# A change to a kernel

A Trainium2 kernel in raw Bass. Each change is traced through the code before it is run; then its result is given, and at the end why.

## The inputs

From the reference program:

~~~python
D_MODEL = 1024
BATCH = 1
SEQ = 1024
DEPTH = 2
DEC_BATCH = 1
DEC_SEQ = 32
PAST_LEN = 512
CHUNK = 64
N_A = DEPTH // 2
N_B = DEPTH - N_A
GLA_HEADS = 4
GLA_DK = D_MODEL // 2 // GLA_HEADS
GLA_DV = D_MODEL // GLA_HEADS
GLA_GATE_RANK = 16
GLA_TAU = 16.0
MLA_HEADS = 8
NOPE_DIM = 128
ROPE_DIM = 64
V_DIM = 128
Q_RANK = 512
KV_RANK = 256
ROPE_THETA = 10000.0
Q_BLOCK = 128
D_FF = 2816
CONV_W = 3
EPS = 1e-6
kernel_name = "yoco_gla_mla_convglu_stream_step"
_drawn_inputs = setup_inputs
def setup_inputs(seed: int = 0) -> dict:
    key = jax.random.key(seed)
    ks = iter(jax.random.split(key, 40))
    def nrm(shape, scale=1.0):
        return scale * jax.random.normal(next(ks), shape, jnp.float32)
    def gain(shape):
        return 1.0 + nrm(shape, 0.02)
    dk, dv = GLA_HEADS * GLA_DK, GLA_HEADS * GLA_DV
    return {
        "x_prompt": nrm((BATCH, SEQ, D_MODEL)),
        "x_sample": nrm((DEC_BATCH, DEC_SEQ, D_MODEL)),
        "state_gla": nrm((N_A, DEC_BATCH, GLA_HEADS, GLA_DK, GLA_DV)),
        "state_ffn_conv": nrm((DEPTH, DEC_BATCH, CONV_W - 1, D_FF)),
        "cache_mla_ckv": nrm((DEC_BATCH, PAST_LEN, KV_RANK)),
        "cache_mla_kpe": nrm((DEC_BATCH, PAST_LEN, ROPE_DIM)),
        "norm_mix": gain((DEPTH, D_MODEL)),
        "norm_ffn": gain((DEPTH, D_MODEL)),
        "w_ffn_in": nrm((DEPTH, D_MODEL, 2 * D_FF), D_MODEL ** -0.5),
        "ffn_conv_w": nrm((DEPTH, CONV_W, D_FF), CONV_W ** -0.5),
        "ffn_conv_b": nrm((DEPTH, D_FF), 0.02),
        "w_ffn_out": nrm((DEPTH, D_FF, D_MODEL), 0.5 * D_FF ** -0.5),
        "w_gla_in": nrm((N_A, D_MODEL, 2 * dk + 2 * dv), D_MODEL ** -0.5),
        "w_gla_a1": nrm((N_A, D_MODEL, GLA_GATE_RANK), D_MODEL ** -0.5),
        "w_gla_a2": nrm((N_A, GLA_GATE_RANK, dk), GLA_GATE_RANK ** -0.5),
        "b_gla_a": nrm((N_A, dk), 0.1),
        "gla_out_norm": gain((N_A, GLA_DV)),
        "w_gla_out": nrm((N_A, dv, D_MODEL), 0.5 * dv ** -0.5),
        "w_mla_dq": nrm((N_B, D_MODEL, Q_RANK), D_MODEL ** -0.5),
        "mla_q_norm": gain((N_B, Q_RANK)),
        "w_mla_uq": nrm((N_B, Q_RANK, MLA_HEADS * (NOPE_DIM + ROPE_DIM)), Q_RANK ** -0.5),
        "mla_qn_norm": gain((N_B, NOPE_DIM)),
        "mla_qp_norm": gain((N_B, ROPE_DIM)),
        "w_mla_out": nrm((N_B, MLA_HEADS * V_DIM, D_MODEL), 0.5 * (MLA_HEADS * V_DIM) ** -0.5),
        "kv_stream_norm": gain((D_MODEL,)),
        "w_mla_dkv": nrm((D_MODEL, KV_RANK + ROPE_DIM), D_MODEL ** -0.5),
        "mla_kv_norm": gain((KV_RANK,)),
        "w_mla_ukv": nrm((KV_RANK, MLA_HEADS * (NOPE_DIM + V_DIM)), KV_RANK ** -0.5),
        "mla_kn_norm": gain((NOPE_DIM,)),
        "mla_kp_norm": gain((ROPE_DIM,)),
    }
def setup_inputs(seed=0):
    import zlib
    import numpy as np
    out = dict(_drawn_inputs(seed))
    spreads = {}
    factors = {'cache_mla_kpe': 3.42,
     'ffn_conv_b': 6.778,
     'gla_out_norm': 8.0,
     'mla_q_norm': 8.0,
     'mla_qn_norm': 8.0,
     'mla_qp_norm': 30.233,
     'kv_stream_norm': 2.774,
     'mla_kv_norm': 3.056,
     'mla_kn_norm': 8.0,
     'mla_kp_norm': 9.134}
    for name, (base, spread) in spreads.items():
        noise = np.random.default_rng([zlib.crc32(name.encode()), seed]).standard_normal(out[name].shape)
        drawn = base * np.exp(spread * noise) if base else spread * noise
        out[name] = __import__('jax').numpy.asarray(drawn.astype(out[name].dtype))
    for name, factor in factors.items():
        out[name] = (out[name] * factor).astype(out[name].dtype)
    return out
~~~

## The kernel

This version passes the check below. Parts that the changes do not touch are left out, as marked.

~~~python
from contextlib import ExitStack
import numpy as np
import concourse.bass as bass
from concourse import mybir
F32 = mybir.dt.float32
F32R = mybir.dt.float32r
U32 = mybir.dt.uint32
ALU = mybir.AluOpType
ACT = mybir.ActivationFunctionType
AX = mybir.AxisListType
P = 128
D = 1024
KD = D // P
SEQ, DEC, PAST = 1024, 32, 512
T = SEQ + DEC
# ... lines 16 to 18 left out
GH, DK, DV, GRANK = 4, 128, 256, 16
# ... lines 20 to 23 left out
MH, NOPE, ROPE, QR, KVR = 8, 128, 64, 512, 256
NKEY = SEQ + PAST + DEC
# ... lines 26 to 28 left out
SCALE = float(NOPE + ROPE) ** -0.5
MASKED = -1e30
FF = 2816
NF = FF // P
# ... lines 33 to 43 left out
TOK = [(t * P, P) for t in range(NG)] + [(SEQ, DEC)]
R_MIX, R_FFN, R_KVS, R_GON, R_BA, R_QN, R_KVN, R_KN, R_QNN, R_QP, R_KP = \
# ... lines 46 to 48 left out
def constants():
# ... lines 50 to 61 left out
    pos = np.concatenate([np.arange(SEQ), PAST + np.arange(DEC)]).astype(np.float32)
# ... lines 63 to 67 left out
def build(nc, A, O):
    ctx = ExitStack()
    with ctx:
# ... lines 71 to 82 left out
        R = W + 4 * WC
        SM = R + 18272
# ... lines 85 to 88 left out
        par = at("par", [P, 4, P], SM + 3 * P + 448)
# ... lines 90 to 132 left out
        fg = [at(f"fg{i}", [P, T + 8], 6144 + i * (T + 8)) for i in range(2)]
        fc = at("fc", [P, T], R + 16896)
        sm = [at(f"sm{i}", [P, 2 + DEC], R + 16896 + T + i * (DEC + 8)) for i in range(2)]
        HB = HK * TH
        hflat = at("hflat", [P, 2 * KD * TH + KD * TH], R + HB)
        T_AT = {"T3": (R, R + HB), "T4": (R + 7 * HB, R + 2 * HB),
                "T1": (R + 6 * HB, R + 3 * HB), "T2": (R + 5 * HB, R + 4 * HB)}
# ... lines 140 to 147 left out
        GA_AT = [T_AT[n] for n in ("T2", "T2", "T1")]
# ... lines 149 to 222 left out
        SECOND = {"prod": ("z_mm", 12), "snap": ("z_ln", 24), "t_hi": ("b_exp", GH), "s_hi": ("o_root", NCH * GH),
                  "summed": ("z_min", 12), "t_sum": ("z_log", 12), "s_sum": ("z_scan", 12), "t_lo_dve": ("qb", GH),
# ... lines 225 to 230 left out
        def S(name):
            name = SECOND[name][0] if name in SECOND else name
            if name not in sems:
                sems[name] = ctx.enter_context(nc.semaphore(name))
            return sems[name]
        def apart(dve):
            dve.memset(scrap[:, :], 0.0)
        def chunk(c0, it=None, pairs=0):
            dyn = 0 if it is None else it * (2 * pairs)
            half = 0 if it is None else it * pairs
# ... lines 241 to 285 left out
        PIECES = [(0, 0, TC, 0), (1, 0, TC, TC), (2, 0, SEQ - 2 * TC, 2 * TC), (2, SEQ - 2 * TC, DEC, SEQ + 2)]
# ... lines 287 to 301 left out
        def norm_add_pool(pool, n, j, k):
# ... lines 303 to 309 left out
            pool.tensor_tensor(total, sq_row(n, ring_row(q, 0)) if k == 1 else total, sq_row(n, ring_row(q, k)),
                               ALU.add).then_inc(S("sq_added"), 1)
        def norm_act(act, n, m, blocks, split=None, first=0):
# ... lines 313 to 318 left out
            if split is not None:
# ... lines 320 to 335 left out
        def norm_root_act(act, n, j):
            act.wait_ge(S("sum_mm"), NCH * n + j + 1)
            root = ps[:, SUM_BANKS[j], 0:TC]
            act.activation(root, root, ACT.Ln, bias=epsc[:, 0:1], scale=1.0 / D).then_inc(S("norm_root"), 1)
            act.wait_ge(S("norm_root"), 2 * (NCH * n + j) + 1)
            act.activation(root, root, ACT.Exp, scale=-0.5).then_inc(S("norm_root"), 1)
# ... lines 342 to 353 left out
        def x_root_act(act, j):
            act.wait_ge(S("sum_mm"), j + 1)
            act.activation(ps[:, j, 0:TC], ps[:, j, 0:TC], ACT.Ln, bias=epsc[:, 0:1], scale=1.0 / D)\
               .then_inc(S("norm_root"), 1)
            act.wait_ge(S("norm_root"), 2 * j + 1)
            act.activation(ps[:, j, 0:TC], ps[:, j, 0:TC], ACT.Exp, scale=-0.5).then_inc(S("norm_root"), 1)
# ... lines 360 to 380 left out
        def norm_h_dve(dve, n, row, j, k):
# ... lines 382 to 384 left out
            if row is None:
                dve.tensor_tensor(h32[:, k, tc(j)], xT[:, k, tc(j)], root, ALU.mult).then_inc(S("h32"), 1)
                return
            dve.scalar_tensor_tensor(raw_row(n, j, k), like_raw(xT[:, k, tc(j)], n, j), par[:, 0, row + k:row + k + 1],
                                     like_raw(root, n, j), ALU.mult, ALU.mult).then_inc(S("h32"), 1)
# ... lines 390 to 399 left out
        def down_norm_dve(dve, before, n, m, row, banks, after=None, first=0):
            for i in range(first, KD * NCH):
# ... lines 402 to 407 left out
                if after is not None:
# ... lines 409 to 446 left out
        def down_pe(pe, c, before, a_hi, a_lo, bufs=None, ready=None, banks=C_BANKS,
# ... lines 448 to 452 left out
            for i in range(KD * NCH):
                m, j = tile_of(i, by_chunk)
                if ready is not None and m == 0:
# ... lines 456 to 462 left out
                if after is not None:
                    after(i)
        def down_add(dve, before, i, j, m, banks):
            dve.wait_ge(S("down_mm"), before + i + 1)
            dve.tensor_tensor(xT[:, m, tc(j)], xT[:, m, tc(j)], ps[:, banks[i % len(banks)], 0:TC], ALU.add)\
               .then_inc(S("down_added"), 1)
        def down_dve(dve, before, banks=C_BANKS, by_chunk=True):
# ... lines 470 to 495 left out
        ROWS = [m for pair in PAIRS for m in pair]
        LOADS = [("X11", 0), ("group", 0), ("X21", 0), ("T1", 0), ("T3", 0), ("T4", 0), ("X22", 0), ("T2", 0),
                 ("X11", 1), ("X21", 1), ("T2", 1), ("T1", 1), ("T3", 1), ("X22", 1), ("T4", 1), ("group", 1), ("group", 2)]
        LOW_DVE = [("X11", 0), ("X21", 0), ("T1", 0), ("T3", 0), ("X22", 0), ("T2", 0), ("T4", 0),
                   ("X11", 1), ("X21", 1), ("T2", 1), ("T1", 1), ("T3", 1), ("X22", 1), ("T4", 1)]
        LOW_POOL = [("group", 0), ("group", 1), ("group", 2)]
        PER = {"prod": (7, 7), "summed": (4, 7), "s_sum": (4, 4), "s_hi": (2, 4), "s_lo": (3, 4), "snap": (3, 0)}
        T_HIS, T_LOS, T_SUMS = 4 + len(LOADS), 4 + len(LOW_DVE), 4 + 4 * NT
        A_LOADS = len(LOADS)
        def cnt(name, layer, f, n):
            a, b = PER[name]
            return nth(name, layer * (a * NU + b * ND) + (a * (f - 1) if f < NF else a * NU + b * (f - NF)) + n)
# ... lines 508 to 513 left out
        def side(n, f):
            cols = slice(TH, TH + QB)
            if n == "S3" and f % 2:
                return fcr[:, QB:2 * QB], fc[:, 0:QB], fcr[:, 0:QB]
# ... lines 518 to 580 left out
        def sp_a_out(sp, layer, f):
            sp.wait_ge(S("glu"), NF * layer + f + 1)
# ... lines 583 to 586 left out
        def sp_block(sp, layer, name, part):
# ... lines 588 to 591 left out
            if name[0] == "T":
                sp.wait_ge(S("t_stored"), nth("t_stored", 16 * (NT * layer + 4 * part + 4)))
                src = A["s_t"][4 * part:4 * part + 4, :, ("T1", "T3", "T2", "T4").index(name), :].rearrange("q p t -> p q t")
# ... lines 595 to 619 left out
        def sp_ffn(sp, layer, c0, b0):
# ... lines 621 to 668 left out
            sp.wait_ge(S("conv"), NF * layer + NF - 1)
            sp_x_in(sp, layer, 2)
            sp_block(sp, layer, "T1", 0)
            sp.wait_ge(S("conv"), NF * (layer + 1))
            sp_x_in(sp, layer, 3)
            for name in ("T3", "T4", "X22"):
# ... lines 675 to 680 left out
            for f in range(NF, NF + ND):
                last = f == NF + ND - 1
                refill = f == NF + 3
                for n in range(1, 8):
                    if n in (2, 7) or refill or last and n in (3, 4):
                        prod(f, n)
                    if refill:
                        sp_block(sp, layer, ("X11", "X21", "T2", "T1", "T3", "X22", "T4")[n - 1], 1)
# ... lines 689 to 721 left out
        def pe_unit_ffn(pe, layer, c, f):
            slot = c[0]
            def w_in(n):
                return [v[:, n * QB:(n + 1) * QB] for v in (whi[slot], wlo[slot])]
            def w_extra(n):
                return [v[:, n * QB:(n + 1) * QB] for v in (s_hi[f % 2], s_lo[f % 2])]
            def x_part(k0, t0):
                return [lambda k, s, v=v: v[:, k0 + k, t0 + s * HH:t0 + (s + 1) * HH] for v in (hh, hl)]
            def t_part(n):
                return [lambda k, s, v=v: v[:, k, s * HH:(s + 1) * HH] for v in (t_hi[n], t_lo[n])]
            def p1():
                pe.wait_ge(S("w_lo"), c[1] + 1)
                if layer or f > 1:
                    pe.wait_ge(S("snap"), cnt("snap", layer, f, 0))
# ... lines 736 to 742 stand in the diff
            def p6():
                pe.wait_ge(S("s_lo"), cnt("s_lo", layer, f, 2 if f == 1 else 1))
                pe.wait_ge(S("snap"), cnt("snap", layer, f, 1))
                if f == 1:
                    pe.wait_ge(S("t_lo_dve"), nth("t_lo_dve", T_LOS * layer + 1))
                product(U_SUM, w_extra(0), t_part("T2"), True).then_inc(S("prod"), 1)
            def p5():
                pe.wait_ge(S("s_lo"), cnt("s_lo", layer, f, 3 if f == 1 else 2))
                if f == 1:
                    pe.wait_ge(S("t_lo_dve"), nth("t_lo_dve", T_LOS * layer + 2))
                else:
                    pe.wait_ge(S("summed"), cnt("summed", layer, f, 0))
                product(U_SIDE, w_in(2), t_part("T1")).then_inc(S("prod"), 1)
            def p7():
                pe.wait_ge(S("s_lo"), cnt("s_lo", layer, f, 3))
                pe.wait_ge(S("snap"), cnt("snap", layer, f, 2))
                if f == 1:
                    pe.wait_ge(S("t_lo_dve"), nth("t_lo_dve", T_LOS * layer + 3))
                product(U_SUM, w_extra(1), t_part("T3"), True).then_inc(S("prod"), 1)
            def p4():
                pe.wait_ge(S("summed"), cnt("summed", layer, f, 1))
                if f == 1:
                    pe.wait_ge(S("t_lo_dve"), nth("t_lo_dve", T_LOS * layer + 4))
# ... lines 766 to 772 stand in the diff
                    pe.wait_ge(S("summed"), cnt("summed", layer, f, 2))
                    product(U_SIDE, w_extra(2), x_part(HK, TH), True).then_inc(S("prod"), 1)
            products = {"P1": p1, "P2": p2, "P3": p3, "P4": p4, "P5": p5, "P6": p6, "P7": p7}
            for name in ORDER(f):
                products[name]()
        def pe_unit_down(pe, layer, c, f, b0):
            slot, first = c[0], (f - NF) % 4 == 0
            a, part = sum_bank(f), (f - NF) // 4
            def w_in(n):
                return [quarter(v, n, f) for v in (whi[slot], wlo[slot])]
            def w_extra(name):
                return [side(name, f)[i] for i in (0, 2)]
# ... lines 785 to 789 left out
            def p1():
                pe.wait_ge(S("w_lo"), c[1] + 1)
                low_ready("X11")
                if f > NF + 1:
                    pe.wait_ge(S("summed"), cnt("summed", layer, f - 2, 7))
                product(a, w_in(0), x_in("X11")).then_inc(S("prod"), 1)
            def p2():
# ... lines 797 to 799 left out
                else:
                    pe.wait_ge(S("summed"), cnt("summed", layer, f - 1, 7 if f == NF + 1 else 2))
                product(U_DOWN, w_in(1), x_in("X21")).then_inc(S("prod"), 1)
            def p6():
                low_ready("T2")
                pe.wait_ge(S("s_lo"), cnt("s_lo", layer, f, 1))
                pe.wait_ge(S("summed"), cnt("summed", layer, f, 1))
                product(a, w_extra("S2"), x_in("T2"), True).then_inc(S("prod"), 1)
            def p5():
                low_ready("T1")
                pe.wait_ge(S("s_lo"), cnt("s_lo", layer, f, 2))
                product(U_SIDE, w_in(2), x_in("T1")).then_inc(S("prod"), 1)
            def p7():
                low_ready("T3")
                pe.wait_ge(S("s_lo"), cnt("s_lo", layer, f, 3))
                pe.wait_ge(S("summed"), cnt("summed", layer, f, 4 if f == NF else 3))
                product(a, w_extra("S3"), x_in("T3"), True).then_inc(S("prod"), 1)
            def p3():
                low_ready("X22")
                pe.wait_ge(S("s_lo"), cnt("s_lo", layer, f, 4))
                pe.wait_ge(S("summed"), cnt("summed", layer, f, 3 if f == NF else 4))
                product(U_SIDE, w_extra("S4"), x_in("X22"), True).then_inc(S("prod"), 1)
            def p4():
                low_ready("T4")
                if f == NF:
                    pe.wait_ge(S("summed"), cnt("summed", layer, f, 2))
                    product(U_DOWN, w_in(3), x_in("T4")).then_inc(S("prod"), 1)
                else:
                    pe.wait_ge(S("summed"), cnt("summed", layer, f, 5))
# ... lines 829 to 832 left out
        def pe_down_first(pe, layer, c, before):
# ... lines 834 to 836 left out
            pe.wait_ge(S("snap"), cnt("snap", layer, NF, 0))
            for i in range(KD * NCH):
                m, j = ROWS[i // NCH], i % NCH
                if i == 2:
                    pe.wait_ge(S("summed"), cnt("summed", layer, NF, 0))
# ... lines 842 to 847 left out
        def pe_down_ffn(pe, layer, c, before, g, after=None, banks=C_BANKS):
# ... lines 849 to 851 left out
        def pe_ffn(pe, layer, c0, b0, n, m):
# ... lines 853 to 858 left out
            pe.wait_ge(S("summed"), cnt("summed", layer, NF + ND - 1, 6))
# ... lines 860 to 862 left out
        def act_ffn(act, layer, c0, m):
            st = par[:, 3, layer * 2 * NF:(layer + 1) * 2 * NF].rearrange("p (t f) -> p t f", t=2)
            def w_hi_in(f):
                slot, n, loads, _ = unit_chunk(c0, f)
                act.wait_ge(S(f"w_loaded{slot}"), 32 * loads)
                act.activation(whi[slot][:, 0:2 * QB], wraw[slot][:, 0:2 * QB], ACT.Copy).then_inc(S("w_hi"), 1)
            def w_hi_sums(f):
                slot = unit_chunk(c0, f)[0]
                act.wait_ge(S("s_sum"), cnt("s_sum", layer, f, 4))
                act.activation(s_hi[f % 2][:, :], s_raw[f % 2][:, :], ACT.Copy).then_inc(S("s_hi"), 1)
                act.activation(whi[slot][:, 2 * QB:], wraw[slot][:, 2 * QB:], ACT.Copy).then_inc(S("s_hi"), 1)
# ... lines 874 to 878 left out
            def gate_first():
                act.wait_ge(S("row_zeros"), layer + 1)
                act.wait_ge(S("gate_mm"), layer + 1)
                state_in(0)
                for j in range(NCH):
                    act.activation(fg[0][:, 2 + j * TC:2 + (j + 1) * TC], ps[:, A_BANKS[j], 0:TC], ACT.Copy)
                act.activation(sm[0][:, 2:2 + DEC], ps[:, A_BANKS[2], TC - DEC:TC], ACT.Copy).then_inc(S("gate_taken"), 1)
            def up_first():
                act.wait_ge(S("up_mm"), layer + 1)
                act.wait_ge(S("a_stored0"), nth("a_stored0", 16 * NFG * layer))
                act.activation(hf32[:, TH:TH + TC], ps[:, B_BANKS[0], 0:TC], ACT.Copy)
# ... lines 890 to 895 stand in the diff
                    act.wait_ge(S("row_zeros"), layer + 1)
                    act.wait_ge(S("conv"), NF * layer + f - 1)
                    state_in(f)
                if n == 2:
                    act.wait_ge(S(f"a_stored{f % 2}"), nth(f"a_stored{f % 2}", 16 * (NFG * layer + f // 2)))
                    if 3 <= f <= 2 * NT + 2:
                        q, last = (f - 3) // 2, 2 if f % 2 else 4
                        act.wait_ge(S("t_sum"), nth("t_sum", T_SUMS * layer + 4 + 4 * q + last))
                dst = a_rows(f)[:, 0, :] if n == 2 else fg[f % 2][:, 2 + n * TH:2 + (n + 1) * TH]
                if (f, n) == (2, 0):
                    dst = first_left
                act.activation(two_of(dst), two(U_SUM), ACT.Copy).then_inc(S("snap"), 1)
            def gelu(f):
                act.wait_ge(S("conv"), NF * layer + f + 1)
                act.activation(fc[:, :], fc[:, :], ACT.Gelu).then_inc(S("gelu"), 1)
# ... lines 911 to 925 left out
                sem, count = load_count(layer, LOADS.index(("group", g)))
                act.wait_ge(S(sem), nth(sem, count))
                act.activation(fahi[g][:, :, :], fa32[g][:, :, :], ACT.Copy).then_inc(S("t_hi"), 1)
            w_hi_in(1)
            w_hi_sums(1)
            t_high(1, "T1")
            gate_first()
            t_high(2, "T2")
            up_first()
            snap(1, 0)
            t_high(3, "T3")
# ... lines 937 to 954 stand in the diff
            a_high(0)
            snap(NF - 1, 2)
            block_hi("X21", 0)
            w_hi_in(NF)
            gelu(NF - 1)
            block_hi("T1", 0)
            side_hi(NF, "S2")
            w_hi_side(NF)
            side_hi(NF, "S3")
            side_hi(NF, "S4")
            for name in ("T3", "T4", "X22", "T2"):
                block_hi(name, 0)
            for f in range(NF + 1, NF + ND):
                w_hi_in(f)
                if f == NF + 4:
# ... lines 970 to 973 left out
                    block_hi("T1", 1)
                    w_hi_side(f)
                    block_hi("T3", 1)
# ... lines 977 to 989 left out
        def dve_ffn(dve, layer, c0, b0, m):
            cv = par[:, 1 + layer, :]
            def s_sums(f):
# ... lines 993 to 1005 left out
                if f == NF + 1:
                    dve.wait_ge(S("glu"), NF * (layer + 1))
                dve.tensor_tensor(s3, w[0], w[2], ALU.subtract).then_inc(S("s_sum"), 1)
                dve.wait_ge(S("s_sum"), cnt("s_sum", layer, f, 1))
                dve.tensor_tensor(w[2], w[2], w[3], ALU.add).then_inc(S("s_sum"), 1)
# ... lines 1011 to 1017 left out
            def pair_sum(q, name):
                f1, f2 = 2 * q + 1, 2 * q + 2
                n = ("T1", "T3", "T2", "T4").index(name)
                t1, t3, t2, t4 = [h32[:, k, TH:T] for k in range(HK)]
                k1, k2 = [[a_rows(f_)[:, b, :] for b in range(2)] for f_ in (f1, f2)]
                out, x, y = {"T1": (t1, k1[1], k1[0]), "T3": (t3, k2[1], k1[1]),
                             "T2": (t2, k2[1], t1), "T4": (t4, k2[0], t2)}[name]
                if name == "T1":
                    dve.wait_ge(S("t_stored"), nth("t_stored", 16 * (NT * layer + q)))
                    dve.wait_ge(S("glu"), NF * layer + f2 + 1)
                if name == "T4":
                    dve.wait_ge(S("t_sum"), nth("t_sum", T_SUMS * layer + 4 + 4 * q + 3))
                dve.tensor_tensor(out, x, y, ALU.subtract).then_inc(S("t_sum"), 1)
            def t_sum(name):
                x11, x21, x12, x22 = [t_raw[n] for n in ("T3", "T4", "T1", "T2")]
                if name == "T1":
# ... lines 1034 to 1040 left out
                elif name == "T3":
# ... lines 1042 to 1065 left out
            def gate_left(f):
                v = two_of(fg[f % 2][:, 2:2 + TH])
                dve.wait_ge(S("snap"), cnt("snap", layer, f, 1))
                dve.wait_ge(S("prod"), cnt("prod", layer, f, 2))
                if f == 2:
                    dve.wait_ge(S("conv"), NF * layer + 1)
                dve.tensor_tensor(v, two_of(first_left) if f == 2 else v, two(U_DOWN), ALU.add).then_inc(S("summed"), 1)
            def up_right(f):
                left, right = [two_of(a_rows(f)[:, n, :]) for n in range(2)]
                dve.wait_ge(S("snap"), cnt("snap", layer, f, 3))
                dve.tensor_tensor(right, left, two(U_SIDE), ALU.add).then_inc(S("summed"), 1)
            def up_left(f):
                left = two_of(a_rows(f)[:, 0, :])
                dve.wait_ge(S("prod"), cnt("prod", layer, f, ORDER(f).index("P4") + 1))
                dve.wait_ge(S("summed"), cnt("summed", layer, f, 3 if f == 1 else 2))
                dve.tensor_tensor(left, left, two(U_DOWN), ALU.add).then_inc(S("summed"), 1)
            def gate_right(f):
                v = two_of(fg[f % 2][:, 2 + TH:2 + T])
                if f == 1:
                    dve.wait_ge(S("snap"), cnt("snap", layer, f, 2))
                    dve.wait_ge(S("prod"), cnt("prod", layer, f, ORDER(f).index("P5") + 1))
                    dve.tensor_tensor(v, v, two(U_EARLY), ALU.add).then_inc(S("conv_step"), 1)
                    dve.wait_ge(S("conv_step"), STEPS(0))
                else:
                    dve.wait_ge(S("prod"), cnt("prod", layer, f, ORDER(f).index("P3") + 1))
                dve.tensor_tensor(v, v, two(U_SIDE), ALU.add).then_inc(S("summed"), 1)
            def STEPS(f):
                return 3 * (NF * layer + f) + layer + 1
            def conv(f, between=None):
                g, s_ = fg[f % 2], sm[f % 2]
# ... lines 1096 to 1110 stand in the diff
                for n, col in enumerate((SEQ, T)):
                    dve.tensor_copy(sv[:, n, :, f:f + 1], g[:, col:col + 2])
                if between is not None:
                    between()
                dve.wait_ge(S("conv_step"), steps + 2)
                dve.scalar_tensor_tensor(fc[:, 0:SEQ], g[:, 0:SEQ], cv[:, f:f + 1], fc[:, 0:SEQ], ALU.mult, ALU.add)
                dve.wait_ge(S("conv_step"), steps + 3)
                dve.scalar_tensor_tensor(fc[:, SEQ:T], s_[:, 0:DEC], cv[:, f:f + 1], fc[:, SEQ:T],
                                         ALU.mult, ALU.add).then_inc(S("conv"), 1)
# ... lines 1120 to 1126 stand in the diff
                hi, raw, lo = xblock(name)
                wait_hi(dve, layer, name, part)
                dve.tensor_tensor(lo, raw, hi.bitcast(F32), ALU.subtract).then_inc(S("t_lo_dve"), 1)
            def side_lo(f, name):
                dve.wait_ge(S("s_hi"), cnt("s_hi", layer, f, {"S2": 1, "S3": 3, "S4": 4}[name]))
                hi, raw, lo = side(name, f)
                dve.tensor_tensor(lo, raw, hi.bitcast(F32), ALU.subtract).then_inc(S("s_lo"), 1)
            def x_ready(p):
                sem = f"x_back{p % 2}"
                dve.wait_ge(S(sem), nth(sem, 16 * (2 * layer + p // 2 + 1)))
            def into_x(f, n):
# ... lines 1138 to 1143 left out
                dve.wait_ge(S("summed"), cnt("summed", layer, f, n - 1))
                dve.wait_ge(S("prod"), cnt("prod", layer, f, n))
                for m, half, bank in places:
                    row = two_of(xT[:, PAIRS[p][m], half * TH:(half + 1) * TH])
                    last = dve.tensor_tensor(row, row, two(bank), ALU.add)
                last.then_inc(S("summed"), 1)
            def first_add(i):
# ... lines 1151 to 1154 left out
                dve.tensor_tensor(xT[:, m, tc(j)], xT[:, m, tc(j)], ps[:, FIRST_BANKS[i % 6], 0:TC], ALU.add)\
# ... lines 1156 to 1160 left out
            for i in range(2):
                last = dve.memset(fg[i][:, 0:2], 0.0)
            last.then_inc(S("row_zeros"), 1)
            s_sums(1)
            t_sum("T1")
# ... lines 1166 to 1168 left out
            t_sum("T3")
# ... lines 1170 to 1172 left out
            t_low("T1", 1)
            t_low("T3", 3)
            gate_left(1)
            t_low("T4", 4)
            s_sums(2)
            w_low_in(2)
            gate_right(1)
            up_right(1)
            up_left(1)
            conv(0)
            gate_left(2)
# ... lines 1184 to 1201 stand in the diff
                up_left(f)
                if f == NF - 1:
                    block_lo("X21", 0)
                if pair is not None:
                    pair_sum(pair, "T2")
                    pair_sum(pair, "T4")
                gate_right(f)
                if f < NF - 1:
                    conv(f)
            conv(NF - 1, lambda: first_adds(0, 1))
            first_adds(2, 3, 4, 5, 6)
            glu(NF - 1)
# ... lines 1214 to 1218 left out
            block_lo("T1", 0)
# ... lines 1220 to 1222 left out
            block_lo("T3", 0)
# ... lines 1224 to 1226 left out
            for f in range(NF, NF + ND):
# ... lines 1228 to 1242 left out
                if f == NF + 4:
                    block_lo("T1", 1)
                    into_x(f, 1)
                    block_lo("T3", 1)
# ... lines 1247 to 1335 left out
        def level_cols(hl_):
            return T if 2 * hl_ <= DEC else SEQ
# ... lines 1338 to 1370 left out
        def pe_gla_head(pe, h, banks, after=None):
# ... lines 1372 to 1387 left out
            def level(n_):
# ... lines 1389 to 1395 left out
                if 2 * hl_ <= DEC:
                    rhs = gqd[:, SEQ:T].rearrange("p (b u t) -> p b u t", u=2, t=hl_)[:, :, 1, :]
                    out_ = ps[0:DEC, C_BANKS[1], 0:DEC // 2].rearrange("p (b t) -> p b t", t=hl_)
# ... lines 1399 to 1411 left out
            pe.matmul(ps[0:DEC, C_BANKS[0], 0:DEC], gq[:, 1, SEQ:T], gq[:, 0, SEQ:T],
# ... lines 1413 to 1416 left out
            def r_unit(i, j, between=None):
# ... lines 1418 to 1424 left out
                for k in range(KD):
# ... lines 1426 to 1429 left out
                    if between is not None:
# ... lines 1431 to 1519 left out
        def act_gla_qk(act, n, i, j):
            act.wait_ge(S("qk_mm"), n)
            act.activation(gq[:, i, tc(j)], ps[:, (A_BANKS, B_BANKS)[i][j], 0:TC], ACT.Copy,
                           scale=DK ** -0.5 if i == 0 else 1.0).then_inc(S("qk_sb"), 1)
        def act_gla_decays(act, h, n_):
# ... lines 1525 to 1527 left out
            act.activation(v[:, :, hl_:2 * hl_], v[:, :, hl_:2 * hl_], ACT.Exp, scale=1.0 / TAU)
            act.activation(v[:, :, 0:hl_], v[:, :, 0:hl_], ACT.Exp, scale=-1.0 / TAU)\
               .then_inc(S("lvl_exp"), 1)
        def act_gla_start(act):
# ... lines 1532 to 1538 left out
            def z_abs(j, h):
# ... lines 1540 to 1542 left out
                act.activation(zab[h][:, tc(j)], ps[:, Z_BANKS[j][h], 0:TC], ACT.Abs,
                               bias=par[:, 0, R_BA + h:R_BA + h + 1]).then_inc(S("z_abs"), 1)
            def z_soft(j, h):
                u = GH * j + h
                act.wait_ge(S("z_abs"), u + 1)
                act.activation(zab[h][:, tc(j)], zab[h][:, tc(j)], ACT.Exp, scale=-1.0).then_inc(S("z_ln"), 1)
                act.wait_ge(S("z_ln"), 2 * u + 1)
                act.activation(zab[h][:, tc(j)], zab[h][:, tc(j)], ACT.Ln, bias=ones[:, 0:1]).then_inc(S("z_ln"), 1)
# ... lines 1551 to 1580 left out
        def act_gla_head(act, h, final=False):
# ... lines 1582 to 1596 left out
            act.activation(ge[:, :], ge[:, :], ACT.Exp, scale=1.0 / TAU).then_inc(S("end_exp"), 1)
# ... lines 1598 to 1600 left out
            act.activation(gqd[:, :], bh, ACT.Exp, scale=1.0 / TAU).then_inc(S("b_exp"), 1)
            act.activation(ebl[:, 0:NG], bh[:, 0:SEQ].rearrange("p (g t) -> p g t", t=GRP)[:, :, GRP - 1],
                           ACT.Exp, scale=1.0 / TAU)
            act.activation(ebl[:, NG:NG + 1], bh[:, T - 1:T], ACT.Exp, scale=1.0 / TAU).then_inc(S("end_b"), 1)
# ... lines 1605 to 1607 left out
            for i, (g0, ng, n) in enumerate(((0, 4, P), (4, 4, P), (8, 1, DEC))):
# ... lines 1609 to 1620 left out
            for r_ in range(6):
                vt, part = r_ // 3, r_ % 3
                t0, n = ((0, 512), (512, 512), (SEQ, DEC))[part]
# ... lines 1624 to 1629 left out
            for j in range(NCH):
                act.wait_ge(S("o_sum_mm"), h * NCH + j + 1)
                act.activation(gq[:, 0, tc(j)], ps[:, B_BANKS[j], 0:TC], ACT.Ln, bias=epsc[:, 0:1],
                               scale=1.0 / DV).then_inc(S("o_ln"), 1)
                act.wait_ge(S("o_ln"), h * NCH + j + 1)
                act.activation(gq[:, 0, tc(j)], gq[:, 0, tc(j)], ACT.Exp, scale=-0.5).then_inc(S("o_root"), 1)
# ... lines 1636 to 1668 left out
        def dve_gla_head(dve, h, final, between=None):
# ... lines 1670 to 1676 left out
            def lvl_qk(n_):
# ... lines 1678 to 1686 left out
                dve.tensor_tensor(blocks(gqd, hl_, n)[:, :, hl_:2 * hl_], blocks(gq[:, 0, :], hl_, n)[:, :, hl_:2 * hl_],
                                  e[:, :, hl_:2 * hl_], ALU.mult)
                dve.tensor_tensor(blocks(gkd, hl_, n)[:, :, 0:hl_], blocks(gq[:, 1, :], hl_, n)[:, :, 0:hl_],
                                  e[:, :, 0:hl_], ALU.mult).then_inc(S("lvl_qk"), 1)
            def lvl_P(n_):
# ... lines 1692 to 1695 left out
                if 2 * hl_ <= DEC:
                    dve.copy_predicated(
                        gP[0:DEC, SEQ:T].rearrange("p (b u t) -> p b u t", u=2, t=hl_)[:, :, 1, :],
                        m[0:DEC, 0:DEC // 2].rearrange("p (b t) -> p b t", t=hl_),
                        ps[0:DEC, C_BANKS[1], 0:DEC // 2].rearrange("p (b t) -> p b t", t=hl_))
# ... lines 1701 to 1708 left out
            for i in range(2):
                v = gP[:, 512 * i:512 * (i + 1)].rearrange("p (g t) -> p g t", t=P)
                last = dve.tensor_tensor(v, ps[:, C_BANKS[i], :].rearrange("p (g t) -> p g t", t=P),
                                         ident[:, :].rearrange("p (o t) -> p o t", o=1).broadcast_to([P, 4, P]),
                                         ALU.mult)
# ... lines 1714 to 1716 left out
            dve.tensor_tensor(gP[0:DEC, SEQ:T], ps[0:DEC, C_BANKS[0], 0:DEC], ident[0:DEC, 0:DEC], ALU.mult)\
               .then_inc(S("lvl_P"), 1)
            dve.wait_ge(S("lvl_P"), h * 9 + 2)
            for n_ in range(len(LEVELS)):
# ... lines 1721 to 1725 left out
                if between is not None:
                    between(n_)
            dve.wait_ge(S("lvl_qk"), h * 7 + 7)
            for v, b, n in ((ge[:, 0:SEQ], bh[:, 0:SEQ], GRP), (ge[:, SEQ:T], bh[:, SEQ:T], DEC)):
# ... lines 1730 to 1733 left out
            dve.tensor_tensor(ge[:, :], ge[:, :], gq[:, 1, :], ALU.mult).then_inc(S("kdec"), 1)
            dve.wait_ge(S("b_exp"), h + 1)
            dve.tensor_tensor(gqd[:, :], gqd[:, :], gq[:, 0, :], ALU.mult).then_inc(S("qb"), 1)
# ... lines 1737 to 1739 left out
            for g in range(NG + 1):
# ... lines 1741 to 1744 left out
                else:
                    dve.wait_ge(S("state"), h * 9 + g)
                    old = gS0[:, :] if g == NG else gS[:, g - 1, :]
                    dve.scalar_tensor_tensor(gS[:, g, :], old, ebl[:, g:g + 1], src, ALU.mult, ALU.add)\
                       .then_inc(S("state"), 1)
            for j in range(NCH):
                dve.wait_ge(S("o_root"), h * NCH + j + 1)
                for i in range(2):
                    last = dve.scalar_tensor_tensor(go[:, i, tc(j)], go[:, i, tc(j)],
                                                    par[:, 0, R_GON + i:R_GON + i + 1],
                                                    gq[:, 0, tc(j)], ALU.mult, ALU.mult)
                last.then_inc(S("o_normed"), 1)
            for j in range(NCH):
                dve.wait_ge(S("o_normed"), h * NCH + j + 1)
                dve.wait_ge(S("r_silu"), h * 6 + 4 + j)
                dve.tensor_tensor(go[:, :, tc(j)], go[:, :, tc(j)], gsr[:, :, tc(j)], ALU.mult)\
# ... lines 1761 to 1772 left out
        def dve_gla(dve):
# ... lines 1774 to 1777 left out
            def z_min(j, h):
                dve.wait_ge(S("z_abs"), GH * j + h + 1)
                dve.tensor_scalar(gb[:, h, tc(j)], ps[:, Z_BANKS[j][h], 0:TC],
                                  par[:, 0, R_BA + h:R_BA + h + 1], 0.0, ALU.add, ALU.min).then_inc(S("z_min"), 1)
# ... lines 1782 to 1786 left out
            def z_scan(j, h):
# ... lines 1788 to 1790 left out
                dve.tensor_tensor_scan(gb[:, h, scan_cols(j)], zcm[:, scan_cols(j)], gb[:, h, scan_cols(j)], 0.0,
                                       ALU.mult, ALU.add).then_inc(S("z_scan"), 1)
# ... lines 1793 to 1796 left out
            dve.tensor_copy(par[:, 0, 2 * KD:P], ps[:, 7, 2 * KD:P])
            dve.tensor_copy(par[:, 1:4, :], ps[:, 7, P:4 * P].rearrange("p (t c) -> p t c", c=P)).then_inc(S("par_sb"), 1)
# ... lines 1799 to 1831 left out
        def pool_gla_head(pool, h, final=False):
            split_parts(pool, gc(h, 2), range(8), 8)
            pool_split(pool, gc(h, 3), WC)
            for j in range(NCH):
                pool.wait_ge(S("o_sq"), h * 6 + 4 + j)
                pool.tensor_tensor(gq[:, 0, tc(j)], gq[:, 0, tc(j)], gq[:, 1, tc(j)], ALU.add).then_inc(S("o_pair"), 1)
# ... lines 1838 to 1843 left out
        def pool_gla(pool):
            def x_pairs(j):
                for i in range(KD // 2):
                    pool.wait_ge(S("sq0"), KD * j + 2 * i + 2)
                    pool.tensor_tensor(x_square(2 * i), x_square(2 * i), x_square(2 * i + 1), ALU.add)\
# ... lines 1849 to 1884 left out
        def scale_dve(dve, i, ks=range(KD)):
# ... lines 1886 to 1889 left out
            for k in ks:
                v = wraw[slot][:, k * n:(k + 1) * n]
                row = MLA_ROW[i] + k
                last = dve.tensor_scalar(v, v, par[:, 0, row:row + 1], None, ALU.mult)
# ... lines 1894 to 2061 left out
        def act_unit(act, i):
# ... lines 2063 to 2094 left out
            act.activation(sq_buf(p, kind, hp)[:, cols], src, ACT.Ln, bias=epsc[:, 0:1], scale=1.0 / rows)\
# ... lines 2096 to 2098 left out
        def act_root(act, i):
# ... lines 2100 to 2102 left out
            act.activation(sq_buf(p, kind, hp)[:, 0:width], sq_buf(p, kind, hp)[:, 0:width], ACT.Exp, scale=-0.5)\
               .then_inc(S("root"), 1)
        def dve_unit(dve, i):
            p, kind, hp, j = PREP[i]
            bank = unit_bank(i)
            if PREP[i] in HILO:
# ... lines 2109 to 2111 left out
                dve.tensor_tensor(square, raw, raw, ALU.mult).then_inc(S("sq_dve"), 1)
# ... lines 2113 to 2116 left out
            elif kind == "v":
# ... lines 2118 to 2123 left out
                else:
                    last = dve.tensor_copy(vst[0:DEC, :, 12:13, :], src[0:DEC, :, 0:1, :])
                last.then_inc(S("unit_dve"), 1)
            elif kind == "r":
# ... lines 2128 to 2131 left out
                dve.tensor_tensor(arp[:, :], ps[:, bank, 0:TC], cos[:, 1, tc(j)], ALU.mult).then_inc(S("unit_dve"), 1)
                dve.tensor_tensor(v, v, cos[:, 0, tc(j)], ALU.mult).then_inc(S("rope_cos"), 1)
                wait_taken(dve, PREP[i])
                dve.wait_ge(S("rope_cos"), p * NCH + j + 1)
                dve.tensor_tensor(v, v, arp[:, :], ALU.add).then_inc(S("rope_sum"), 1)
        def dve_norm(dve, i):
            p, kind, hp, j = PREP[i]
            if kind in ("ks", "qs", "ps") and j == LAST[kind]:
# ... lines 2140 to 2143 left out
                dve.scalar_tensor_tensor(buf[:, 0:width], buf[:, 0:width], par[:, 0, row:row + 1], sq[:, 0:width],
                                         ALU.mult, ALU.mult).then_inc(S("normed"), 1)
# ... lines 2146 to 2153 left out
        def load_v(sp, h):
# ... lines 2155 to 2157 left out
            sp.dma_start(av[h % 2][0:DEC, KT - 1, :], A["s_v"][h][0:DEC, n:n + P])\
# ... lines 2159 to 2163 left out
        def sp_prep(sp, p):
# ... lines 2165 to 2182 left out
            def v_out():
                wait_taken(sp, (p, "v", 0, 6))
                for hp in range(2):
                    sp.dma_start(A["s_v"][2 * p + hp][:, 0:(KT - 1) * P], vst[:, hp, 0:KT - 1, :].rearrange("p t v -> p (t v)"))\
                      .then_inc(S("v_left"), 16)
                    sp.dma_start(A["s_v"][2 * p + hp][0:DEC, (KT - 1) * P:KT * P], vst[0:DEC, hp, KT - 1, :])\
# ... lines 2189 to 2226 left out
        ATT = [(t * P, P, 0, P * (t + 1)) for t in range(NG)] + [(SEQ, DEC, SEQ, PAST + DEC)]
# ... lines 2228 to 2391 left out
        def act_att(act):
            for s in range(NS + 2):
# ... lines 2394 to 2403 left out
                if 1 <= s <= NS:
# ... lines 2405 to 2409 left out
                    for r_ in range(ROUNDS[s - 1]):
# ... lines 2411 to 2416 left out
                        if t == NG and r_ == ROUNDS[s - 1] - 1:
                            nt -= 1
                            act.activation(buf[0:DEC, i0 + nt, 0:m], ps[0:DEC, bank, nt * P:nt * P + m], ACT.Copy)
                        src = ps[:, bank, 0:nt * P].rearrange("p (k q) -> p k q", q=P)
                        act.activation(buf[:, i0:i0 + nt, 0:m], src[:, :, 0:m], ACT.Copy).then_inc(S("probsT"), 1)
                if s < NS:
# ... lines 2423 to 2429 left out
                    act.activation(aP[s % 2][0:m, 0:nk], flat[0:m, score_col(s):score_col(s) + nk], ACT.Exp,
                                   bias=nb[0:m, s % 2:s % 2 + 1], scale=SCALE,
# ... lines 2432 to 2455 left out
        def dve_att(dve):
            def add(s, place):
# ... lines 2458 to 2461 left out
            for s in range(NS + 2):
                if s < NS:
# ... lines 2464 to 2473 left out
                    dve.tensor_scalar(nb[0:m, two], mx[0:m, two], -SCALE, None, ALU.mult).then_inc(S("neg_max"), 1)
                if s == 1:
                    dve_norm(dve, AT_UNIT[(MP - 1, "qs", 0, 2)])
                add(s, 0)
# ... lines 2478 to 2485 left out
                if early:
                    add(s, 1)
                if s < NS:
# ... lines 2489 to 2493 left out
                    dve.tensor_scalar(aP[s % 2][0:m, 0:nk], aP[s % 2][0:m, 0:nk], rl[0:m, two],
                                      None, ALU.mult).then_inc(S("probs"), 1)
                if s == 1:
                    dve_norm(dve, len(PREP) - 1)
                if not early:
                    add(s, 1)
# ... lines 2500 to 2526 left out
        SWAPS = [(0, 512), (512, 512), (SEQ, DEC)]
# ... lines 2528 to 2637 left out
        def act_mla(act):
# ... lines 2639 to 2653 left out
            for j in range(NCH):
                last = act.activation(cqr[:, 0, tc(j)], ps[:, B_BANKS[j], 0:TC], ACT.Ln, bias=epsc[:, 0:1],
                                      scale=1.0 / KVR)
# ... lines 2657 to 2668 left out
            act.activation(cqr[:, 0, :], cqr[:, 0, :], ACT.Exp, scale=-0.5).then_inc(S("ckv_root"), 1)
            act.wait_ge(S("kpe_mm"), 2)
            for j in range(NCH):
                last = act.activation(kq[:, tc(j)], ps[:, A_BANKS[j], 0:TC], ACT.Ln,
                                      bias=epsc[:, 0:1], scale=1.0 / ROPE)
            last.then_inc(S("kpe_root"), 1)
            act.wait_ge(S("kpe_root"), 1)
            act.activation(kq[:, :], kq[:, :], ACT.Exp, scale=-0.5).then_inc(S("kpe_root"), 1)
# ... lines 2677 to 2711 left out
            def cq_root(j):
                root = cqs[:, 0, tc(j)]
                act.wait_ge(S("cq_mm"), 5 + j)
                act.activation(root, ps[:, CQ_SUM_BANKS[j], 0:TC], ACT.Ln, bias=epsc[:, 0:1], scale=1.0 / QR)\
                   .then_inc(S("cq_ln"), 1)
                act.wait_ge(S("cq_ln"), 2 * j + 1)
                act.activation(root, root, ACT.Exp, scale=-0.5).then_inc(S("cq_ln"), 1)
# ... lines 2719 to 2748 left out
        def dve_mla(dve):
# ... lines 2750 to 2759 left out
            for i in range(2):
                last = dve.scalar_tensor_tensor(cqr[:, 2 + i, :], cqr[:, 2 + i, :], par[:, 0, R_KVN + i:R_KVN + i + 1],
                                                cqr[:, 0, :], ALU.mult, ALU.mult)
            last.then_inc(S("ckv_normed"), 1)
            dve.wait_ge(S("kpe_root"), 2)
            dve.scalar_tensor_tensor(kpe[:, :], kpe[:, :], par[:, 0, R_KP:R_KP + 1],
                                     kq[:, :], ALU.mult, ALU.mult).then_inc(S("kpe_done"), 1)
            for part, (t0, n) in enumerate(SWAPS):
                dve.wait_ge(S("kpe_mm"), part + 3)
                dve.tensor_tensor(kq[:, t0:t0 + n], ps[:, C_BANKS[part % 2], 0:n],
                                  cos[:, 1, t0:t0 + n], ALU.mult).then_inc(S("kpe_done"), 1)
            dve.tensor_tensor(kpe[:, :], kpe[:, :], cos[:, 0, :], ALU.mult).then_inc(S("kpe_done"), 1)
            dve.wait_ge(S("kpe_done"), 5)
            dve.tensor_tensor(kpe[:, :], kpe[:, :], kq[:, :], ALU.add).then_inc(S("kpe_done"), 1)
# ... lines 2774 to 2782 left out
            for i in (1, 3):
                dve.wait_ge(S("cq_sb"), i + 1)
                dve.tensor_tensor(cqs[:, i, :], cqr[:, i, :], cqr[:, i, :], ALU.mult).then_inc(S("cq_sq_dve"), 1)
            def cq_norm(j):
                dve.wait_ge(S("cq_ln"), 2 * j + 2)
                for i in range(4):
                    dve.scalar_tensor_tensor(cqr[:, i, tc(j)], cqr[:, i, tc(j)], par[:, 0, R_QN + i:R_QN + i + 1],
                                             cqs[:, 0, tc(j)], ALU.mult, ALU.mult).then_inc(S("cq_normed"), 1)
# ... lines 2791 to 2815 left out
        def pool_mla(pool):
# ... lines 2817 to 2828 left out
            for j in range(NCH):
                for i in (0, 2):
                    pool.wait_ge(S("cq_sq"), i // 2 + 1)
                    pool.wait_ge(S("cq_sq_dve"), i // 2 + 1)
                    pool.tensor_tensor(cqs[:, i, tc(j)], cqs[:, i, tc(j)], cqs[:, i + 1, tc(j)], ALU.add)\
# ... lines 2834 to 2839 left out
        def sp_mla(sp):
# ... lines 2841 to 2865 left out
            sp.dma_start(O["ckv_sample"][0], ost[2][0:DEC, 2, 0:KVR]).then_inc(S("outs_left"), 16)
            sp.dma_start(O["kpe_sample"][0], ost[2][0:DEC, 2, KVR:CP]).then_inc(S("outs_left"), 16)
# ... lines 2868 to 2917 left out
        def _(sp):
# ... lines 2919 to 2976 left out
            for layer in range(2):
                for s_, name in enumerate(("ffn_prompt", "ffn_sample")):
                    sp.dma_start(O[name][layer, 0].rearrange("t (f p) -> (t f) p", p=P),
                                 css[s_ * 44:(s_ + 1) * 44, layer, :]).then_inc(S("y_left"), 16)
# ... lines 2981 to 3022 left out
        def _(dve):
# ... lines 3024 to 3034 left out
            dve.tensor_copy(par[:, 0, 0:2 * KD], ps[:, 3, 0:2 * KD]).then_inc(S("par_sb"), 1)
# ... lines 3036 to 3085 left out
OUTPUTS = [("y_prompt", (1, SEQ, D)), ("y_sample", (1, DEC, D)), ("gla_prompt", (1, 1, GH, DK, DV)),
           ("ffn_prompt", (2, 1, 2, FF)), ("ckv_prompt", (1, SEQ, KVR)), ("kpe_prompt", (1, SEQ, ROPE)),
           ("gla_sample", (1, 1, GH, DK, DV)), ("ffn_sample", (2, 1, 2, FF)),
           ("ckv_sample", (1, DEC, KVR)), ("kpe_sample", (1, DEC, ROPE))]
# ... lines 3090 to 3107 left out
~~~

## The check

Each version is built for the chip and then run in the instruction-level simulator with its race detector on. The run must end, and the outputs must be finite and agree with the reference within bounds. A version can fail by a data race, a semaphore race, a deadlock, NaN or inf, wrong values, a read of memory that it has not written, or a refusal by the build. The simulator fills memory that was never written with NaN and refuses most reads of bytes that still belong to an earlier tile.

## Change 1, to the kernel above

~~~diff
--- before.py
+++ after.py
@@ -736,7 +736,7 @@
                 product(U_SUM, w_in(0), x_part(0, 0)).then_inc(S("prod"), 1)
             def p2():
                 if f == 1:
-                    pe.wait_ge(S("gate_taken"), 2 * layer + 1)
+                    pe.wait_ge(S("gate_taken"), 4 * layer + 1)
                 else:
                     pe.wait_ge(S("summed"), cnt("summed", layer, f, -(f > 2)))
                 product(U_DOWN, w_in(1), x_part(HK, 0)).then_inc(S("prod"), 1)
@@ -766,7 +766,7 @@
                 product(U_DOWN, w_in(3), t_part("T4")).then_inc(S("prod"), 1)
             def p3():
                 if f == 1:
-                    pe.wait_ge(S("gate_taken"), 2 * layer + 2)
+                    pe.wait_ge(S("gate_taken"), 4 * layer + 2)
                     pe.wait_ge(S("s_lo"), cnt("s_lo", layer, f, 2))
                     product(U_EARLY, w_extra(2), x_part(HK, TH)).then_inc(S("prod"), 1)
                 else:
@@ -890,6 +890,16 @@
                 act.activation(middle(hf32, TH + TC, T - TC),
                                ps[:, B_BANKS[1], 0:TC].rearrange("p (a b) -> p a b", a=2), ACT.Copy)
                 act.activation(hf32[:, 2 * T - TC:2 * T], ps[:, B_BANKS[2], 0:TC], ACT.Copy).then_inc(S("gate_taken"), 1)
+            def conv_base(f):
+                if f:
+                    act.wait_ge(S("summed"), cnt("summed", layer, f, 2))
+                    act.wait_ge(S("glu"), NF * layer + f)
+                else:
+                    act.wait_ge(S("gate_taken"), 4 * layer + 1)
+                cv = par[:, 1 + layer, :]
+                act.activation(fc[:, :], fg[f % 2][:, 2:2 + T], ACT.Identity,
+                               bias=cv[:, f + 3 * NF:f + 3 * NF + 1],
+                               scale=cv[:, f + 2 * NF:f + 2 * NF + 1]).then_inc(S("gate_taken"), 1)
             def snap(f, n):
                 act.wait_ge(S("prod"), cnt("prod", layer, f, ORDER(f).index(("P1", "P6", "P7")[n]) + 1))
                 if n == (1 if f == 2 else 0):
@@ -937,18 +947,31 @@
             w_hi_in(2)
             t_high(4, "T4")
             snap(1, 1)
+            conv_base(0)
             snap(1, 2)
             w_hi_sums(2)
-            for f in range(2, NF):
+            snap(2, 0)
+            snap(2, 1)
+            gelu(0)
+            w_hi_in(3)
+            conv_base(1)
+            w_hi_sums(3)
+            snap(2, 2)
+            snap(3, 0)
+            gelu(1)
+            snap(3, 1)
+            gelu(2)
+            w_hi_in(4)
+            w_hi_sums(4)
+            snap(3, 2)
+            for f in range(4, NF):
                 snap(f, 0)
-                gelu(f - 1 if f > 2 else 0)
+                gelu(f - 1)
                 if f < NF - 1:
                     w_hi_in(f + 1)
                     snap(f, 1)
                     w_hi_sums(f + 1)
                     snap(f, 2)
-                if f == 2:
-                    gelu(1)
             act_split(act, group_chunk(c0, 0), WC)
             snap(NF - 1, 1)
             block_hi("X11", 0)
@@ -1096,15 +1119,19 @@
                 steps = STEPS(f)
                 if f:
                     dve.wait_ge(S("summed"), cnt("summed", layer, f, 4))
-                    dve.tensor_copy(s_[:, 2:2 + DEC], g[:, 2 + SEQ:2 + T])
+                    last = dve.tensor_copy(s_[:, 2:2 + DEC], g[:, 2 + SEQ:2 + T])
                     dve.wait_ge(S("glu"), NF * layer + f)
+                if f < 2:
+                    dve.wait_ge(S("gate_taken"), 4 * layer + 3 + f)
+                    if f:
+                        last.then_inc(S("conv_step"), 1)
+                        dve.wait_ge(S("conv_step"), steps + 1)
                 else:
-                    dve.wait_ge(S("gate_taken"), 2 * layer + 1)
-                dve.tensor_scalar(fc[:, :], g[:, 2:2 + T], cv[:, f + 2 * NF:f + 2 * NF + 1],
-                                  cv[:, f + 3 * NF:f + 3 * NF + 1], ALU.mult, ALU.add).then_inc(S("conv_step"), 1)
-                dve.wait_ge(S("conv_step"), steps + 1)
+                    dve.tensor_scalar(fc[:, :], g[:, 2:2 + T], cv[:, f + 2 * NF:f + 2 * NF + 1],
+                                      cv[:, f + 3 * NF:f + 3 * NF + 1], ALU.mult, ALU.add).then_inc(S("conv_step"), 1)
+                    dve.wait_ge(S("conv_step"), steps + 1)
                 dve.scalar_tensor_tensor(fc[:, 0:SEQ], g[:, 1:1 + SEQ], cv[:, f + NF:f + NF + 1], fc[:, 0:SEQ],
-                                         ALU.mult, ALU.add).then_inc(S("conv_step"), 1)
+                                         ALU.mult, ALU.add).then_inc(S("conv_step"), 1 if f else 2)
                 dve.scalar_tensor_tensor(fc[:, SEQ:T], s_[:, 1:1 + DEC], cv[:, f + NF:f + NF + 1], fc[:, SEQ:T],
                                          ALU.mult, ALU.add).then_inc(S("conv_step"), 1)
                 sv = csv[:, layer, :].rearrange("p (s t f) -> p s t f", s=2, t=2)
@@ -1120,7 +1147,7 @@
             def glu(f):
                 dve.wait_ge(S("gelu"), NF * layer + f + 1)
                 if f == 0:
-                    dve.wait_ge(S("gate_taken"), 2 * layer + 2)
+                    dve.wait_ge(S("gate_taken"), 4 * layer + 2)
                 v = a_rows(f)
                 dve.tensor_tensor(v, v, fc[:, :].rearrange("p (b t) -> p b t", b=2), ALU.mult).then_inc(S("glu"), 1)
             def block_lo(name, part):
@@ -1184,18 +1211,22 @@
             glu(0)
             s_sums(3)
             up_right(2)
-            conv(1, lambda: (up_left(2), gate_right(2)))
+            up_left(2)
+            conv(1, lambda: gate_right(2))
             glu(1)
             conv(2)
             for f in range(3, NF):
                 gate_left(f)
                 glu(f - 1)
+                if f == 3:
+                    pair_sum(0, "T1")
+                    pair_sum(0, "T3")
                 if f < NF - 1:
                     s_sums(f + 1)
                 else:
                     block_lo("X11", 0)
                 pair = (f - 3) // 2 if f % 2 and f <= 2 * NT + 1 else None
-                if pair is not None:
+                if pair:
                     pair_sum(pair, "T1")
                     pair_sum(pair, "T3")
                 up_right(f)
~~~

### Trace

**Step 1. Hunks in order.**
- PE `p2` and `p3` (f=1): the `gate_taken` thresholds go from 2 per layer to 4 per layer.
- ACT gains `conv_base(f)`: it reads `fg[f % 2][:, 2:2 + T]` and two columns of `par`, writes `fc`, and increments `gate_taken`.
- ACT schedule: `conv_base(0)` and `conv_base(1)` are inserted. Units 2 and 3 are unrolled, with `gelu`, `snap` and `w_hi_in` reordered; the loop starts at 4.
- DVE `conv`: for f<2 `tensor_scalar` is gone and `conv_step` is made up by other increments.
- DVE `glu(0)`: threshold 4·layer+2.
- DVE schedule: `up_left(2)` moves before `conv(1)`. `pair_sum(0, "T1")` and `"T3"` move before `s_sums(4)`.

**Step 2. Does `gate_taken` count to 4 per layer?** ACT increments in program order: `gate_first`, `up_first`, `conv_base(0)`, `conv_base(1)`. That gives 4l+1, 4l+2, 4l+3 and 4l+4.
- - Consumers: `p2` 4l+1, `conv_base(0)` 4l+1, `p3` 4l+2, `glu(0)` 4l+2, `conv(0)` 4l+3, `conv(1)` 4l+4.
- Layer 1 gives 5 to 8.
- All increments come from one engine, whose queue the Trainium skill calls strict FIFO, so no threshold can be met by another increment.

**Step 3. `conv_base(0)` operands.** Its input is written by `gate_first`: three copies of 352 columns fill `fg[0][:, 2:1058]`. The `sm[0]` copy behind them carries the increment, and `conv_base(0)` waits for 4l+1.
- Bytes 0:2, the zero row, are not read.
- `Identity` computes scale·x+bias. Scale is column `f + 2 * NF` and bias is `f + 3 * NF`, the same pair that `tensor_scalar` multiplied and added.
- Both are [128,1] SBUF pointers, which ACTIVATE takes as scale and bias. The highest column used is 67 of 128.
- Input and output are fp32 SBUF, legal for ScalarE.

**Step 4. Is `fc` free when ACT writes it early?** Formerly DVE wrote it after `up_left(1)`; now ACT writes it after `snap(1,1)`.
- In addresses, `fc` is R+16896 to R+17952. HB is 4·528 = 2112, so T4 ends at R+8·2112 = R+16896, exactly below `fc`. `hflat` ends at R+14784. The T and H buffers in use during unit 1 miss it.
- - In layer 1, earlier users of `fc` are `glu(21)` and the S3 side of odd down units on ACT, DVE and PE. `gate_first` waits `row_zeros` at layer+1, incremented by a DVE memset at the start of `dve_ffn`, behind all those DVE reads.
- Other earlier tenants of that range are in lines left out. `snap(1,1)` also sits behind P6 of unit 1 on PE, after the norm.

Nothing printed overlaps.

**Step 5. `conv_base(1)`.** It waits `summed` at cnt(1, 2). For f=1 DVE's order is `gate_left(1)`, `gate_right(1)`, `up_right(1)`, `up_left(1)`, so 2 means that both halves of `fg[1]` are final.
- `gate_right(1)`'s U_EARLY addition is waited for through `STEPS(0)` before the counted addition.
- It also waits `glu` ≥ 22l+1, so `glu(0)` has read `fc`. `gelu(0)` is earlier on ACT.
- Later overwrites of `fg[1]` come in `snap(3,0)`, behind it on ACT and behind a wait for `conv(1)`.

**Step 6. `conv_step` by hand, layer 0.** `gate_right(1)` gives 1 = `STEPS(0)`.
- `conv(0)`: the first `scalar_tensor_tensor` adds 2, giving 3 = steps+2; the second adds 1, giving 4 = steps+3. The two waits name exactly those. The sample half cannot satisfy steps+2 alone, as it adds only 1.
- `conv(1)`: `STEPS(1)` = 4. The `sm[1]` copy gives 5, waited for as steps+1. The two products give 6 and 7.
- `conv(2)`: `STEPS(2)` = 7, with `tensor_scalar` as before.
- Layer 1: 66 + 1 + 1 = 68 after `gate_right(1)`, against `STEPS(0)` = 3·22+1+1 = 68.

The Trainium skill says a DVE drain does not make a same-engine read after write safe. The copy into `s_` is therefore the suspect, and `dve.wait_ge(S("conv_step"), steps + 1)` orders it. For f=0, `sm[0]` comes from ACT, under the `gate_taken` wait.
- `last.then_inc` is attached after two waits were emitted, but to the copy's own instruction object. Nothing shown refuses that.

**Step 7. Can the reordered queues deadlock?** The ACT order is `snap(1,1)`, base 0, `snap(1,2)`, sums 2, `snap(2,0)`, `snap(2,1)`, `gelu(0)`, in 3, base 1, sums 3, `snap(2,2)`, `snap(3,0)`, `gelu(1)`, `snap(3,1)`, `gelu(2)`, in 4, sums 4, `snap(3,2)`.
- `snap(2,1)` needs P6(2) and `conv(0)`. `conv(0)` needs base 0 and unit 1 sums, all earlier. P6(2) needs `snap(2,0)` and `s_lo` of unit 2, after sums 2.
- DVE: `gate_left(2)` needs `snap(2,0)`; `glu(0)` needs `gelu(0)`; then `s_sums(3)`. Base 1 needs `glu(0)`, and sums 3 needs `s_sums(3)`. `up_right(2)` needs `snap(2,2)`, whose ACT predecessors are satisfied by then.
- - `up_left(2)` needs P4(2), whose own wait is only for `gate_left(2)`. `conv(1)` then needs base 1, done. Its `gate_right(2)` needs P3(2), which needs `up_right(2)`.
- `snap(3,0)` needs `conv(1)` and P1(3); P1(3) needs all three unit 2 snaps. `gelu(1)` then releases `glu(1)`.
- `snap(3,1)` needs P6(3). P2(3) waits for three of unit 2's sums, P5(3) for four; both are complete with `gate_right(2)`. If P4(3) stood ahead it would need `gate_left(3)`, which needs `snap(3,0)`, not `snap(3,1)`.
- `gelu(2)` needs `conv(2)`, which needs `glu(1)`, done.

No cycle. Pool's queue is left out. The load for unit 3 was already needed by `w_hi_in(3)` ahead of `gelu(1)`, so it does not hang on `glu(1)`.

**Step 8. Do delayed or advanced accesses expose buffers?**
- `w_hi_in(4)` still follows `snap(3,0)`, hence P1(3) and, by PE's program order, all of unit 2.
- `snap(2,1)` overwrites the right half of `fg[0]` behind its own `conv` wait.
- `up_left(2)` reads U_DOWN; P2(3) overwrites it only after count 3 of unit 2, which is still `up_left(2)`.

These only move work later or keep the count order.

**Step 9. `pair_sum(0)` moved.** It waits `glu` ≥ 22l+3, which is `glu(2)`, immediately before it. The `t_sum` order T1, T3, T2, T4 is unchanged, and `if pair:` skips only q=0, while T2 and T4 keep `is not None`. `snap(3,2)` waits for T1 and T3 before refilling `a_rows(3)`. ACT's sums 4 waits for `s_sums(4)`, now later on DVE, but neither pair sum waits on ACT work behind it. No value changes.

**Step 10. Weighing.** No fault was found. The riskiest new access is ACT's write of `fc` in `conv_base(1)` beside DVE's reads; `act.wait_ge(S("glu"), NF * layer + f)` closes one side and `gate_taken` 4l+3+f the other. The left-out Pool lines and early tenants of `fc` remain as residual risk. The forecast is that the version passes.

Verdict before the run: it passes the check (chance of passing: 84 in 100).

### Result

The version passed the check.

## Why change 1 passed

A near version failed with a data race:

~~~text
RaceCondition: Single-core race (core 0)
READ(sm1_114) without proper synchronization with prior op WRITE(sm1_114) which is DVE instruction #558, but this READ is only synchronized with DVE instructions through #556.
Prior Instruction I-6531 : DVE TensorCopy wait:S[z_min]>=16 out=[dt.float32@sm1_114_set+2:[[34, 128], [1, 32]]] in=[dt.float32@fg1_111_set+1026:[[1064, 128], [1, 32]]] 
[cut]
~~~

From that version to this one:

~~~diff
--- before.py
+++ after.py
@@ -1120,8 +1120,11 @@
                 if f:
                     dve.wait_ge(S("summed"), cnt("summed", layer, f, 4))
-                    dve.tensor_copy(s_[:, 2:2 + DEC], g[:, 2 + SEQ:2 + T])
+                    last = dve.tensor_copy(s_[:, 2:2 + DEC], g[:, 2 + SEQ:2 + T])
                     dve.wait_ge(S("glu"), NF * layer + f)
                 if f < 2:
                     dve.wait_ge(S("gate_taken"), 4 * layer + 3 + f)
+                    if f:
+                        last.then_inc(S("conv_step"), 1)
+                        dve.wait_ge(S("conv_step"), steps + 1)
                 else:
                     dve.tensor_scalar(fc[:, :], g[:, 2:2 + T], cv[:, f + 2 * NF:f + 2 * NF + 1],
@@ -1129,5 +1132,5 @@
                     dve.wait_ge(S("conv_step"), steps + 1)
                 dve.scalar_tensor_tensor(fc[:, 0:SEQ], g[:, 1:1 + SEQ], cv[:, f + NF:f + NF + 1], fc[:, 0:SEQ],
-                                         ALU.mult, ALU.add).then_inc(S("conv_step"), 2 if f < 2 else 1)
+                                         ALU.mult, ALU.add).then_inc(S("conv_step"), 1 if f else 2)
                 dve.scalar_tensor_tensor(fc[:, SEQ:T], s_[:, 1:1 + DEC], cv[:, f + NF:f + NF + 1], fc[:, SEQ:T],
                                          ALU.mult, ALU.add).then_inc(S("conv_step"), 1)
~~~

The easiest place to break was `conv(1)`. Its `tensor_copy` fills `s_[:, 2:2 + DEC]`, and a later `scalar_tensor_tensor` on DVE reads `s_[:, 1:1 + DEC]`.

In the passing kernel the `tensor_scalar` behind that copy incremented `conv_step`, and `dve.wait_ge(S("conv_step"), steps + 1)` covered the copy too. Change 1 moves that `tensor_scalar` to ACT for f<2, so its increment goes.

This version puts `last.then_inc(S("conv_step"), 1)` on the copy and waits for `steps + 1`. With `STEPS(1)` = 4 the copy gives 5 and the two products give 6 and 7. For f=0, ACT fills `sm[0]`, so the first product adds 2: 1, 3, 4.

The near version had neither line and used `2 if f < 2 else 1`. Its message names the write: I-6531, a DVE TensorCopy from `fg1` into `sm1` at +2, 32 columns, waiting `z_min` ≥ 16 (`summed` maps there with offset 12, plus 4). The READ is synchronized only through #556, not #558. The reader's id is cut; likely it is the `s_[:, 1:1 + DEC]` product.

The rule is a skill page's: the DRAIN makes no same-engine read after write safe. The message applies it.

On a chip. No chip run of this version is shown, and a pass in the simulator leaves that open.

The trace in hindsight. The forecast was right. Step 6 decided it: it named the copy into `s_` as the suspect and closed it with the `steps + 1` wait, the very lines that separate the near version. Its counts recompute: 1, 3, 4; then 5, 6, 7; and 68 in layer 1. No step's conclusion is false; step 3's "Bytes 0:2" is a slip, since the zero row is columns 0:2 of fp32, which is eight bytes.

Step 10 ranked the `fc` write as riskiest, though the near run broke at `sm1`. Step 4 rested partly on left-out lines (earlier tenants of `fc`, and `fcr`), and step 7 on Pool's unseen queue. The pass settles both in the simulator, and also step 6's question whether `then_inc` may be attached after later waits were emitted.

To carry over. When an instruction is moved to another engine, list every earlier write that its semaphore increment also covered for same-engine readers, and check that each is still covered by some waited increment or an explicit drain.
